# A change to a kernel

A Trainium2 kernel in raw Bass. Each change is traced through the code before it is run; then its result is given, and at the end why.

## The inputs

From the reference program:

~~~python
D_MODEL = 1024
BATCH = 1
SEQ = 256
DEPTH = 1
DEC_BATCH = 8
DEC_SEQ = 1
PAST_LEN = 2048
PAGE_SIZE = 128
MLA_HEADS = 8
Q_LORA = 256
KV_LORA = 128
QK_NOPE = 128
QK_ROPE = 64
V_HEAD = 128
ROPE_THETA = 10000.0
ATTN_SCALE = (QK_NOPE + QK_ROPE) ** -0.5
Q_BLOCK = 128
GLA_HEADS = 4
GLA_DK = 128
GLA_DV = 256
GLA_RANK = 16
GLA_TAU = 16.0
GLA_CHUNK = 64
N_MEM = 256
MEM_HEADS = 4
MEM_HEAD_DIM = 128
N_EXPERTS = 32
TOP_K = 4
D_FF = 1024
SWIGLU_LIMIT = 7.0
SWIGLU_ALPHA = 1.702
EPS = 1e-6
MLA_V_WIDTH = MLA_HEADS * V_HEAD
GLA_K_WIDTH = GLA_HEADS * GLA_DK
GLA_V_WIDTH = GLA_HEADS * GLA_DV
MEM_WIDTH = MEM_HEADS * MEM_HEAD_DIM
IN_SPLITS = (Q_LORA, KV_LORA, QK_ROPE, GLA_K_WIDTH, GLA_K_WIDTH, GLA_V_WIDTH, GLA_V_WIDTH, GLA_RANK, D_MODEL, D_MODEL)
D_IN = Q_LORA + KV_LORA + QK_ROPE + 2 * GLA_K_WIDTH + 2 * GLA_V_WIDTH + GLA_RANK + 2 * D_MODEL
kernel_name = "hybrid_mla_gla_moe_decode_step"
~~~

The reference program's inputs, by name, type and shape:

~~~text
x_prompt: float32 [1, 256, 1024]
x_sample: float32 [8, 1, 1024]
cache_kv_latent: float32 [1, 160, 128, 128]
cache_k_rope: float32 [1, 160, 128, 64]
state_gla: float32 [1, 8, 4, 128, 256]
cache_mem_k: float32 [1, 8, 256, 4, 128]
cache_mem_v: float32 [1, 8, 256, 4, 128]
page_table: int32 [8, 16]
mem_prompt: float32 [1, 256, 1024]
g_attn: float32 [1, 1024]
w_in: float32 [1, 1024, 5584]
g_q: float32 [1, 256]
g_kv: float32 [1, 128]
w_uq: float32 [1, 256, 1536]
w_uk: float32 [1, 128, 8, 128]
w_uv: float32 [1, 128, 8, 128]
w_a2: float32 [1, 16, 512]
b_a: float32 [1, 512]
g_gla: float32 [1, 256]
w_o_mla: float32 [1, 1024, 1024]
w_o_gla: float32 [1, 1024, 1024]
w_out: float32 [1, 1024, 1024]
g_mem: float32 [1, 1024]
w_mk: float32 [1, 1024, 512]
w_mv: float32 [1, 1024, 512]
g_cross: float32 [1, 1024]
w_mq: float32 [1, 1024, 512]
w_mo: float32 [1, 512, 1024]
g_ffn: float32 [1, 1024]
w_router: float32 [1, 1024, 32]
b_router: float32 [1, 32]
w_gate_up: float32 [1, 32, 1024, 2048]
b_gate_up: float32 [1, 32, 2048]
w_down: float32 [1, 32, 1024, 1024]
b_down: float32 [1, 32, 1024]
g_final: float32 [1024]
~~~

## The kernel

This version passes the check below. Parts that the changes do not touch are left out, as marked.

~~~python
from contextlib import ExitStack
import numpy as np
import concourse.bass as bass
from concourse import mybir
ALU = mybir.AluOpType
ACT = mybir.ActivationFunctionType
F32 = mybir.dt.float32
I32 = mybir.dt.int32
U32 = mybir.dt.uint32
AX = mybir.AxisListType.X
P = 128
D = 1024
KC = D // P
PROMPT, SAMPLE = 256, 8
T = PROMPT + SAMPLE
TILES = [(0, 128), (128, 128), (256, 8)]
H_MLA, NOPE, ROPE, LORA = 8, 128, 64, 128
H_GLA, DK, DV, CH = 4, 128, 256, 64
# ... lines 19 to 26 left out
ATTN_SCALE = float((NOPE + ROPE) ** -0.5)
# ... lines 28 to 34 left out
GAINS = {"g_attn": 0, "g_mem": 8, "g_cross": 16, "g_ffn": 24, "g_final": 32, "g_q": 40, "g_kv": 42, "g_gla": 43, "b_a": 45}
# ... lines 36 to 41 left out
N_CONST = sum(n for _, n in CONSTS.values())
KEPT = CONSTS["before"][0] + CONSTS["before"][1]
A_NORMED, A_TABLE = 19840, 19840 + KC * T
A_SMALL = A_TABLE + N_CONST - KEPT
MOE_END = 13352
ARENA = MOE_END + 3 * SLOT
assert A_SMALL + 896 + 1024 <= ARENA
def constants():
# ... lines 50 to 78 left out
    pick = np.zeros((8, 8, 32), f)
    for b in range(8):
        pick[b, b] = 1
# ... lines 82 to 92 stand in the diff
       + ["gg4", "gg5"] + [f"go{n}" for n in range(4)] + ["gg6", "gg7"]
       + [f"zm{c}" for c in range(8)] + [f"zg{c}" for c in range(5)] + ["spick"] + [f"zg{c}" for c in range(5, 8)]
# ... lines 95 to 97 left out
LI = {n: i for i, n in enumerate(LIN)}
# ... lines 99 to 105 stand in the diff
        + ["cwt"])
TI = {n: i for i, n in enumerate(TURN)}
RING = [("in_a", "kr"), ("uq", "qr3"), ("mk", "mk3"), ("mv", "mv1"), ("gv0", "gv3"), ("gq", "gq3"), ("gk", "gk3"), ("gv1", "gv7"),
# ... lines 109 to 112 left out
RING_SLOT = [0, 3, 1, 2, 0, 1, 2, 0, 1, 2, 0, 1, 2, 0, 1, 3, 1, 2, 0, 3, 1, 2, 0]
# ... lines 114 to 120 left out
def build(nc, ins, outs, consts, gains):
# ... lines 122 to 126 left out
    with ctx:
        sems = {}
        def S(name):
            if name not in sems:
                sems[name] = ctx.enter_context(nc.semaphore("s_" + name))
            return sems[name]
        def sb(name, n, dt=F32, p=P):
            return ctx.enter_context(nc.sbuf_tensor(name, [p, n], dt))
        B = [ctx.enter_context(nc.psum_tensor(f"bank{i}", [P, 512], F32)) for i in range(8)]
        TURN_BANKS, SCORE_BANK = [B[5], B[6]], B[7]
# ... lines 137 to 142 left out
        A = sb("arena", ARENA)
# ... lines 144 to 146 left out
        def con(name, p=P):
            o, n = CONSTS[name]
            return C[0:p, o:o + n] if o < KEPT else table[0:p, o - KEPT:o - KEPT + n]
        ident, ones = con("ident"), con("ones")
        def slot(n):
            if n < RING_SLOTS:
                return ring[:, n * SLOT:(n + 1) * SLOT]
            o = {6: MOE_END, 7: 0, 8: MOE_END + SLOT, 9: MOE_END + 2 * SLOT}[n]
            return A[:, o:o + SLOT]
        def view(o, n, b=None):
            v = A[:, o:o + n]
            return v if b is None else v.rearrange("p (a b) -> p a b", b=b)
        X = ring[:, 4 * SLOT:6 * SLOT]
# ... lines 160 to 172 left out
        def small(n, b=None):
            v = view(o[0], n, b)
            o[0] += n
# ... lines 176 to 183 stand in the diff
        KEYS_LATENT = [15408, 2048, 3072, 7328, 16432, 4160, 5184, A_SMALL + 896]
        KEYS_ROPE = [17456, 10496, 11008, 12608, 17968, 11552, 12064, 14816]
        KTl, KTr = [view(a, 1024) for a in KEYS_LATENT], [view(a, 512) for a in KEYS_ROPE]
        def both_halves(keys, at, j, rows, c, block):
            v = keys[j][rows, 32 * c:32 * c + 32]
            return bass.AP(v.tensor, v.offset, [list(v.ap[0]), [at[j + 4] - at[j], 2], [block, 8], [1, 32]])
        ukT = view(7328, 1024)
# ... lines 191 to 203 stand in the diff
        b_r = sb("b_router_sb", NE)
        def lin_bank(name):
            return B[LI[name] % 4]
        def turn_bank(name):
            return B[7] if name == "cwt" else TURN_BANKS[TI[name] % 2]
        def turn_sem(name):
# ... lines 210 to 215 stand in the diff
            eng.wait_ge(S("product_full"), LI[name] + 1)
# ... lines 217 to 221 left out
        def w_ready(eng, name):
            n = RI[name]
            eng.wait_ge(S(f"slot{RING_SLOT[n]}_loaded"), 16 * (len(before_in_slot(n)) + 1))
# ... lines 225 to 232 left out
        lat = [xview(1024 * i, 1024, 128) for i in range(4)]
        rop = [xview(4096 + 512 * i, 512) for i in range(4)]
        pv = xview(5408, 512, 128)
        o_past = xview(5920, 256, 128)
# ... lines 237 to 256 left out
        vs_tok = view(A_SMALL + 256, 256)
# ... lines 258 to 266 stand in the diff
                return [(v_tok[:, c, 512 * g:512 * g + 512], P, (0, 512))]
# ... lines 268 to 331 left out
        def hn_part(i):
            tt, g = ROWS[i]
            n = TILES[tt][1]
            src = row_bank(i)[0:n, :].rearrange("t (p k) -> t k p", k=KC)
# ... lines 336 to 339 left out
        def _(sp):
# ... lines 341 to 456 left out
            sp.wait_ge(S(f"slot{DOWN_SLOT[0]}_used"), npass * N_DOWN)
            r = GAINS["g_final"]
            sp.dma_start(g_rows, gains[r:r + KC, :].rearrange("(o c) p -> o (c p)", o=1).to_broadcast([P, D])).then_inc(S("g_rows"), 16)
            for tt, (t0, n) in enumerate(TILES):
                dst = y_prompt[0, t0:t0 + n, :] if tt < 2 else y_sample[:, 0, :]
# ... lines 462 to 464 left out
                sp.dma_start(dst, y_tok[0:n, tt, :]).then_inc(S("y_stored"), 16)
# ... lines 466 to 473 stand in the diff
            for g in range(4):
# ... lines 475 to 479 left out
            def store_state(b):
                pool.wait_ge(S("state_half"), 2 * b + 2)
# ... lines 482 to 488 stand in the diff
            pool.wait_ge(S("idx"), 2)
            pool.wait_ge(S("turn_full"), TI["m7"] + 1)
            for n in range(16):
# ... lines 492 to 494 left out
                if n == 7:
                    turned(pool, "ckvt")
                    turned(pool, "krt")
                    for tt, (t0, m) in enumerate(TILES):
                        dl = o_lat_p[0, 0, t0:t0 + m, :] if tt < 2 else o_lat_s[0, :, 0, :]
                        dr = o_rope_p[0, 0, t0:t0 + m, :] if tt < 2 else o_rope_s[0, :, 0, :]
                        pool.dma_start(dl, ckv_tok[0:m, tt, :]).then_inc(S("stored"), 16)
                        pool.dma_start(dr, kr_tok[0:m, tt, :]).then_inc(S("stored"), 16)
            for n in range(16):
# ... lines 504 to 508 left out
                if n == 7:
                    pool.wait_ge(S("mem_k_turned"), 1)
                    for a in range(4):
                        rows = slice(32 * a, 32 * a + 32)
                        pool.dma_start(o_memk_p[0, 0].rearrange("(x i) h d -> i h x d", i=32)[:, :, :, rows],
                                       mk_blocks[rows, :].rearrange("p (h x j) -> p h x j", h=H_MEM, x=8)).then_inc(S("mem_k_stored"), 16)
# ... lines 515 to 581 left out
        def _(pe):
            order = [0, 0]
            def open_bank(name):
                assert LIN[order[0]] == name, name
                order[0] += 1
                if LI[name] >= 4:
                    pe.wait_ge(S("product_out"), LI[name] - 3)
            def lin(name, parts, width, m=P):
                open_bank(name)
                for j, (l, r) in enumerate(parts):
                    mm = nc.tensor.matmul(lin_bank(name)[0:m, 0:width], l, r, start=(j == 0), stop=(j == len(parts) - 1))
                mm.then_inc(S("product_full"), 1)
            def turn(name, parts):
                assert TURN[order[1]] == name, name
                order[1] += 1
                i = TI[name]
                if i >= 2:
                    pe.wait_ge(turn_sem(name), i // 2)
                for at, src in parts:
                    k, m = src.shape[0], src.shape[-1]
                    r = src.base_partition()
                    mm = nc.tensor.transpose(turn_bank(name)[0:m, at:at + k], src, ident[r:r + k, r:r + k])
                mm.then_inc(S("turn_full"), 1)
# ... lines 605 to 652 left out
            def input_half(name, a, m, half):
# ... lines 654 to 662 left out
                if half == 1:
                    mm.then_inc(S("product_full"), 1)
# ... lines 665 to 680 left out
            for g in range(2):
# ... lines 682 to 688 stand in the diff
                turn(f"m{c}", [(128 * t, m_tok[:, t, c * P:(c + 1) * P]) for t in range(2)])
            lin_done(pe, "kr")
            lin("rotk", [(con("rot"), krT)], T)
# ... lines 692 to 700 left out
            for j in range(4):
# ... lines 702 to 707 left out
                mm.then_inc(S("product_full"), 1)
# ... lines 709 to 723 left out
            pe.wait_ge(S("q_copies"), 1)
            open_bank("qb")
            for c in range(4):
                nc.tensor.matmul(lin_bank("qb")[:, 64 * c:64 * c + 64], copies[:, P * c:P * c + P], big4[:, :, PROMPT:T], start=True, stop=True)
                mm = nc.tensor.matmul(lin_bank("qb")[:, 256 + 32 * c:288 + 32 * c], copies[:, P * c:P * c + P], q_pairs[:, :, PROMPT:T],
                                      start=True, stop=True)
# ... lines 730 to 762 stand in the diff
            past_scores(0)
            w_ready(pe, "mv")
            lin("mv0", [(memT[:, k, 0:P], w("mv", 8, 512)[:, k, :]) for k in range(KC)], 512)
# ... lines 766 to 768 left out
            open_bank("ga")
            for k in range(KC):
                rows = slice(32 * (k % 4), 32 * (k % 4) + 32)
# ... lines 772 to 791 stand in the diff
                        turn_last_rows(f"v{4 + g}", [gvT[:, 4 * g + j, T - 32:T] for j in range(4)])
                    for tt in range(2):
                        for g in range(2):
                            turn(f"v{2 * tt + g}", [(128 * j, gvT[:, 4 * g + j, P * tt:P * tt + P]) for j in range(4)])
            def values_up(h):
                w_ready(pe, "uv")
# ... lines 798 to 804 stand in the diff
                    for qb, cols in QUERY_BLOCKS:
                        nc.tensor.matmul(SCORE_BANKS[h % 2][:, cols], big4[:, h, qb * P:qb * P + P], ckvT[:, 0:(qb + 1) * P],
# ... lines 807 to 817 left out
            def unit_values(h):
# ... lines 819 to 821 left out
                nc.tensor.matmul(out[:, 0:P], ckv_tok[:, 0, :], t[:, 0, :], start=True, stop=True)
                nc.tensor.matmul(out[:, P:2 * P], ckv_tok[:, 0, :], t[:, 1, :], start=True, stop=False)
# ... lines 824 to 842 stand in the diff
                unit_turn(u)
# ... lines 844 to 848 left out
                turn_at_unit(u)
# ... lines 850 to 855 stand in the diff
                        lin_done(pe, "ol1")
# ... lines 857 to 868 left out
            def chunk_scores(tt):
# ... lines 870 to 876 left out
                mm.then_inc(S("product_full"), 1)
# ... lines 878 to 883 left out
            def chunk_products(h):
                for odd in range(2):
                    open_bank(f"kv{2 * h + odd}")
                for tt in range(2):
                    for odd in range(2):
                        rows = slice(CH * odd, CH * odd + CH)
# ... lines 890 to 913 left out
            for n in range(4):
                tt, pair = n // 2, n % 2
                open_bank(f"go{n}")
                for h in (2 * pair, 2 * pair + 1):
                    at = DV * (h % 2)
                    for odd in range(2):
                        rows = slice(CH * odd, CH * odd + CH)
# ... lines 921 to 1091 left out
            nc.tensor.matmul(ranks[:, 0:2 * NE], con("before"), take_wide[:, NE:3 * NE], start=False, stop=False)
            nc.tensor.matmul(ranks[:, 2 * NE:3 * NE], ones, take[:, 0, :], start=False, stop=True).then_inc(S("product_full"), 1)
# ... lines 1094 to 1288 left out
        def _(act):
            order = [0]
            steps = [0]
            def link(ins):
                steps[0] += 1
                ins.then_inc(S("act_step"), 1)
                act.wait_ge(S("act_step"), steps[0])
            def out(name, dst, func=ACT.Copy, m=P, width=T, src=None, **kw):
                assert LIN[order[0]] == name, name
                order[0] += 1
                lin_full(act, name)
                nc.scalar.activation(dst, lin_bank(name)[0:m, 0:width] if src is None else src, func, **kw).then_inc(S("product_out"), 1)
# ... lines 1301 to 1303 left out
            def turn_out(name, parts):
                assert TI[name] % 2 == 1, name
                act.wait_ge(S("turn_full"), TI[name] + 1)
                for dst, m, (a, b) in parts:
                    ins = nc.scalar.copy(dst, turn_bank(name)[0:m, a:b])
                ins.then_inc(S("turned_by_act"), 1)
# ... lines 1310 to 1338 left out
            for c in range(1, KC, 2):
                act.wait_ge(S("turn_full"), TI[f"m{c}"] + 1)
# ... lines 1341 to 1354 left out
                out(f"rot{j}", q_turned[:, j, :])
# ... lines 1356 to 1384 stand in the diff
            def early(*numbers):
                for n in numbers:
                    if n < len(EARLY):
                        group, c = EARLY[n][:2], int(EARLY[n][2])
# ... lines 1389 to 1402 stand in the diff
                if u == 1:
                    link(nc.scalar.activation(gb, gb, ACT.Exp, scale=-1.0))
                if u == 2:
                    nc.scalar.activation(gb, gb, ACT.Ln, bias=1.0).then_inc(S("softplus"), 1)
# ... lines 1407 to 1409 left out
                if u == 7:
                    nc.scalar.activation(ge[:, :, PROMPT:T], gla[:, :, PROMPT:T], ACT.Exp, scale=1.0 / 16).then_inc(S("decays"), 1)
# ... lines 1412 to 1414 left out
                if u == 9:
                    nc.scalar.activation(gb[:, :, 0:PROMPT], gb[:, :, 0:PROMPT], ACT.Exp, scale=-1.0 / 16).then_inc(S("k_factors"), 1)
# ... lines 1417 to 1420 left out
            def unit_exp(h):
                act.wait_ge(S("shifted"), h + 1)
                for qb, cols in QUERY_BLOCKS:
                    u = 2 * h + qb
                    ins = nc.scalar.activation(att[h % 2][:, cols], att[h % 2][:, cols], ACT.Exp, bias=nmx[:, u:u + 1],
                                               accum_out=nmx[:, 16 + u:17 + u])
# ... lines 1427 to 1429 left out
            for h in range(8):
# ... lines 1431 to 1444 left out
                for name in AT_UNIT.get(h, []):
                    i = int(name[2])
                    if name[:2] == "uv":
                        if i == 0:
                            act.wait_ge(S("mem_k_stored"), 64)
# ... lines 1450 to 1455 stand in the diff
            out("uv7", big3[:, 7, :])
            def outer_products(b):
                act.wait_ge(S(f"lat{b % 4}"), 16 * (8 + b // 4 + 1))
# ... lines 1459 to 1461 left out
                for half in range(2):
                    if b:
                        act.wait_ge(S("state_half"), 2 * b - 1 + half)
                    for h in (2 * half, 2 * half + 1):
                        ins = nc.scalar.activation(outer[half][:, DV * (h % 2):DV * (h % 2) + DV], v_wide[b % 4][:, DV * h:DV * h + DV], ACT.Copy,
                                                   scale=gkT[:, h, PROMPT + b:PROMPT + b + 1])
# ... lines 1468 to 1470 left out
            def chunk_product(n):
                h, odd = n // 2, n % 2
# ... lines 1473 to 1492 left out
            for n in range(4):
                tt, pair = n // 2, n % 2
                lin_full(act, f"go{n}")
                for j in range(2):
                    i = 2 * n + j
                    nc.scalar.activation(gla_out[:, i, 0:PROMPT], lin_bank(f"go{n}")[:, DV * j:DV * j + DV], ACT.Square,
                                         accum_out=gla_sum[:, i:i + 1]).then_inc(S("gla_squared"), 1)
# ... lines 1500 to 1505 left out
            for c in range(KC):
# ... lines 1507 to 1509 left out
                if c == 3:
                    for h in range(H_GLA):
                        if TI[f"gt{h}"] % 2:
                            act.wait_ge(S("turn_full"), TI[f"gt{h}"] + 1)
                            for j in range(2):
                                ins = nc.scalar.activation(gla_out[:, 2 * h + j, 0:PROMPT], turn_bank(f"gt{h}")[:, DV * j:DV * j + DV], ACT.Copy,
                                                           scale=gT[:, GAINS["g_gla"] + j:GAINS["g_gla"] + j + 1])
# ... lines 1517 to 1560 left out
            def probs_out(h):
                if TI[f"xp{h}"] % 2:
                    turn_out(f"xp{h}", [(xattT[h % 2].rearrange("p a b -> p (a b)"), P, (0, 512))])
# ... lines 1564 to 1677 left out
            def squares_of_rows(tt, g):
                i, n = 2 * tt + g, TILES[tt][1]
                act.wait_ge(S("sum_rows"), i + 1)
                nc.scalar.activation(y_junk[0:n, i, :], Y_BANK[tt][g][0:n, :], ACT.Square, scale=float(D ** -0.5),
                                     accum_out=y_mean[0:n, i:i + 1]).then_inc(S("sum_squared"), 1)
# ... lines 1683 to 1699 left out
        def _(dve):
            V = nc.vector
            steps = [0]
            def link(ins):
                steps[0] += 1
                ins.then_inc(S("dve_step"), 1)
                dve.wait_ge(S("dve_step"), steps[0])
            def turn_out(name, parts):
                assert TI[name] % 2 == 0, name
                dve.wait_ge(S("turn_full"), TI[name] + 1)
                for dst, m, (a, b) in parts:
                    ins = V.tensor_copy(dst, turn_bank(name)[0:m, a:b])
                ins.then_inc(S("turned_by_dve"), 1)
# ... lines 1713 to 1716 left out
            def scale_by_rms(k, src, dst, gain, nchunk, width, dim, rs, groups=1):
# ... lines 1718 to 1721 left out
                V.reciprocal(rs[:, :, 0:width], rs[:, :, 0:width]).then_inc(S("inverse"), 1)
# ... lines 1723 to 1727 left out
            def inverse_of_mean(heads):
                link(V.tensor_scalar(gla_scale[:, heads], gla_sum[:, heads], 1.0 / DV, EPS, ALU.mult, ALU.add))
                V.reciprocal(gla_scale[:, heads], gla_scale[:, heads]).then_inc(S("gla_inverse"), 1)
            def inverse_of_squares(k, dim, rs):
                dve.wait_ge(S("square_sums"), k - 1)
                link(V.tensor_scalar(rs, B[4][:, 0:T], 1.0 / dim, EPS, ALU.mult, ALU.add))
                V.reciprocal(rs, rs).then_inc(S("inverse"), 1)
# ... lines 1735 to 1737 left out
            def bc(v, shape):
                return v.to_broadcast(shape)
# ... lines 1740 to 1742 left out
            V.memset(w_a2_sb, 0.0).then_inc(S("cleared"), 1)
# ... lines 1744 to 1751 stand in the diff
                V.tensor_copy(h_T[:, c, :], X_BANK[c][:, 0:T]).then_inc(S("x_copied"), 1)
# ... lines 1753 to 1760 left out
            def input_out(name, dst):
                lin_full(dve, name)
                V.tensor_tensor(dst, lin_bank(name)[:, 0:T], rstd2[:, 0, :], ALU.mult).then_inc(S("product_out"), 1)
# ... lines 1764 to 1776 left out
            input_out("kr", krT)
# ... lines 1778 to 1784 stand in the diff
                    .then_inc(S("turned_by_dve"), 1)
# ... lines 1786 to 1790 left out
            V.tensor_tensor(krT, krT, rotk, ALU.add).then_inc(S("roped"), 1)
            scale_by_rms(4, ckvT[:, None, :], ckvT[:, None, :], "g_kv", 1, T, LORA, rstd)
            def turn_keys(n):
                j = n % 4
                if n >= 8:
                    dve.wait_ge(S("past_scores"), 1)
                dve.wait_ge(S(f"lat{j}"), 16 * (n // 4 + 1))
                V.transpose(KTl[n % 8], flat(lat[j]))
                dve.wait_ge(S(f"rope{j}"), 16 * (n // 4 + 1))
                V.transpose(KTr[n % 8], rop[j]).then_inc(S("keys_turned"), 1)
            turn_keys(0)
# ... lines 1802 to 1808 stand in the diff
            link(V.tensor_tensor(q_turned, q_turned, bc(con("sin")[:, None, :], [P, 4, T]), ALU.mult))
            V.tensor_tensor(q_pairs, q_pairs, q_turned, ALU.add).then_inc(S("roped"), 1)
# ... lines 1811 to 1813 left out
            V.tensor_tensor(own_lat[:, :, 0:8], big4[:, :, PROMPT:T].rearrange("p h b -> p b h"), bc(ckvT[:, PROMPT:T, None], [P, 8, 8]), ALU.mult)\
                .then_inc(S("q_sample"), 1)
            for odd in range(2):
                half = slice(64 * odd, 64 * odd + 64)
                V.tensor_tensor(own_rope[half, :, odd:8:2], q_pairs[half, :, PROMPT:T].rearrange("p j b -> p b j"),
# ... lines 1819 to 1865 stand in the diff
                    dve.wait_ge(S("turn_full"), TI[f"pt{h - 2}"] + 1)
# ... lines 1867 to 1885 left out
            def recurrence_step(u):
# ... lines 1887 to 1892 left out
                if u in (6, 7):
                    dve.wait_ge(S("cumulated"), 4)
                    for h in (2 * u - 12, 2 * u - 11):
                        bh = gb[:, h, 0:PROMPT].rearrange("p (c t) -> p c t", c=NCH)
                        V.tensor_tensor(gtmp[:, h, 0:PROMPT].rearrange("p (c t) -> p c t", c=NCH), bc(bh[:, :, CH - 1:CH], [P, NCH, CH]), bh,
                                        ALU.subtract).then_inc(S("to_chunk_end"), 1)
# ... lines 1899 to 1916 left out
            unit_scores(1)
# ... lines 1918 to 1928 stand in the diff
                    lin_done(dve, "mk3")
                    V.transpose(mk_blocks, flat(memk)).then_inc(S("mem_k_turned"), 1)
                if h % 2 and h < 7:
                    unit_scores(h + 1)
                    unit_scores(h + 2)
                    unit_probs(h + 1)
# ... lines 1935 to 1940 stand in the diff
                t = PROMPT + b
# ... lines 1942 to 1959 left out
            V.tensor_tensor(AT3, AT3, bc(con("upto")[:, None, :], [P, 8, CH]), ALU.mult).then_inc(S("gla_scores"), 1)
# ... lines 1961 to 2077 left out
                V.tensor_scalar(xs_stat[:, 0:1], xshift[:, 8:9], -1.0, None, ALU.mult).then_inc(S("product_out"), 1)
# ... lines 2079 to 2269 left out
    arrays, ins = {}, []
# ... lines 2271 to 2274 left out
    rows = np.concatenate([np.ascontiguousarray(inputs[name]).reshape(-1, P) for name in GAINS])
# ... lines 2276 to 2284 left out
~~~

## The check

Each version is built for the chip and then run in the instruction-level simulator with its race detector on. The run must end, and the outputs must be finite and agree with the reference within bounds. A version can fail by a data race, a semaphore race, a deadlock, NaN or inf, wrong values, a read of memory that it has not written, or a refusal by the build. The simulator fills memory that was never written with NaN and refuses most reads of bytes that still belong to an earlier tile.

## Change 1, to the kernel above

~~~diff
--- before.py
+++ after.py
@@ -82,11 +82,11 @@
     put("pick", pick.reshape(8, 256))
     return c
 EARLY = [f"gv{c}" for c in range(4)] + [f"gq{h}" for h in range(4)] + [f"gk{h}" for h in range(4)] + [f"gv{c}" for c in range(4, 8)]
-AT_UNIT = {0: ["pv0"], 2: ["pv1"], 3: ["ol0"], 4: ["pv2"], 6: ["pv3"], 7: ["ol1"] + [f"uv{h}" for h in range(7)]}
-TURN_AT_UNIT = {1: ["P1_0", "P1_1"], 2: ["P1_2", "P1_3"], 7: [f"v{n}" for n in (4, 5, 0, 1, 2, 3)]}
+AT_UNIT = {0: ["pv0"], 2: ["pv1", "pw0", "pw1"], 3: ["ol0"], 4: ["pv2"], 6: ["pv3"], 7: ["ol1"] + [f"uv{h}" for h in range(7)]}
+TURN_AT_UNIT = {1: ["pm0", "pm1"], 7: [f"v{n}" for n in (4, 5, 0, 1, 2, 3)]}
 LIN = (["cq0", "cq1", "ckv", "kr", "rotk", "mk0"]
        + [f"qn{h}" for h in range(8)] + [f"qr{j}" for j in range(4)] + [f"rot{j}" for j in range(4)]
-       + [f"ql{h}" for h in range(8)] + ["mk1", "qb", "own0", "own1", "rep0", "rep1", "mk2", "mk3", "mv0", "mv1"]
+       + [f"ql{h}" for h in range(8)] + ["mk1", "qb", "own0", "own1", "mk2", "mk3", "mv0", "mv1"]
        + ["ga"] + EARLY[0:2] + [f"la{h}" for h in range(4)]
        + [n for h in range(8) for n in EARLY[2 + 2 * h:4 + 2 * h] + AT_UNIT.get(h, []) + [f"att{h}"]]
        + ["uv7", "gg0", "A0", "A1", "gg1", "gg2"] + [f"kv{n}" for n in range(4)] + ["gg3"] + [f"kv{n}" for n in range(4, 8)]
@@ -99,7 +99,7 @@
 NORM_CHUNKS = {3: 2, 4: 1, 1: 1}
 BY_CHUNK = ()
 TURN = (["gains0", "gains1", "uk0", "uk1"] + [f"m{c}" for c in range(8)]
-        + ["ckvt", "krt"] + [f"P0_{c}" for c in range(4)]
+        + ["ckvt", "krt"]
         + [n for h in range(8) for n in [f"pt{h}"] + TURN_AT_UNIT.get(h, [])]
         + ["ko0", "ko1"] + [f"gt{h}" for h in range(4)]
         + ["xp0", "xp1", "xm", "xp2", "xp3"]
@@ -176,8 +176,7 @@
             return v
         cq, ckvT, krT, rotk = small(2 * T, T), small(T), small(T), small(T)
         rstd = small(T, T)
-        past_max = small(4, 2)
-        past_bias, past_sum, past_own, past_inv = (small(2) for _ in range(4))
+        past_stat, past_bias = small(4), small(2)
         ckv_tok, kr_tok = small(384, 128), small(192, 64)
         gla_sum, gla_scale = small(9), small(9)
         assert o[0] <= 14816
@@ -191,13 +190,19 @@
         mk_blocks = view(7328, 1024)
         own_lat, own_rope = (view(18480 + 256 * i, 256).rearrange("p (b k) -> p b k", k=32) for i in range(2))
         copies = view(1024, 512)
-        own_rows = view(19248, 256, 128)
-        pages = view(19504, 24)
-        idx = A[:, 19528:19544].bitcast(U32).rearrange("p (i b) -> p i b", i=2)
-        past = slot(3).rearrange("p (g n) -> p g n", g=2)
-        q_blocks = past[:, 1, :].rearrange("p (g n) -> p g n", g=2)[:, :, 0:768].rearrange("p g (c j k) -> p g c j k", c=6, j=4)
-        PAST_BANKS = [B[4], B[5], B[6], B[7]]
-        exps = view(19728, 4)
+        own_scores = view(19248, 64)
+        page_numbers, pages = view(19504, 16), view(19520, 16)
+        idx = A[:, 19536:19568].bitcast(U32).rearrange("p (r i b) -> p r i b", r=2, i=2)
+        q_blocks = slot(3)[:, 0:1536].rearrange("p (c b n) -> p c b n", c=6, b=8)
+        past = [slot(3)[:, 1536:2048], slot(3)[:, 0:512]]
+        past_turned = slot(3)[:, 512:1024]
+        past_wide = slot(3)[:, 2048:4096].rearrange("p (k n) -> p k n", n=32)
+        PAST_BANK = [B[4], B[7]]
+        past_row = view(A_SMALL + 896, 1024)
+        row_maxima, row_sums_of, joint_max, joint_part, joint_total, joint_weight = (
+            past_row[0:1, a:a + n] for a, n in ((0, 256), (256, 256), (512, 64), (576, 320), (896, 64), (0, 256)))
+        past_weight, own_spread, own_weight = view(14816, 2), view(14820, 64), view(14884, 64)
+        head_pattern, past_pick = view(14948, 32), view(14980, 64, 32)
         w_r, w_ga, w_a2_sb = view(A_SMALL, 256), view(A_SMALL + 256, 128), view(A_SMALL + 384, 512)
         ga = view(18816, T)
         w_ga_wide = view(A_SMALL + 256, 144)
@@ -210,6 +215,13 @@
             return S("turned_by_dve" if TI[name] % 2 == 0 else "turned_by_act")
         def turned(eng, name):
             eng.wait_ge(turn_sem(name), TI[name] // 2 + 1)
+        def wide_past_queries(a):
+            rows = slice(32 * a, 32 * a + 32)
+            bank = lin_bank("qb")[rows, :]
+            pairs = [(q_blocks[rows, 0:4, :, 8 * a:8 * a + 8], bank[:, 0:256].rearrange("p (c h b) -> p c b h", c=4, b=8))]
+            for odd in range(2):
+                pairs.append((q_blocks[rows, 4:6, :, 8 * a + odd:8 * a + 8:2], bank[:, 256 + 64 * odd:320 + 64 * odd].rearrange("p (c j b) -> p c b j", c=2, b=8)))
+            return pairs
         def lin_done(eng, name):
             eng.wait_ge(S("product_out"), LI[name] + 1)
         def lin_full(eng, name):
@@ -258,9 +270,9 @@
         v_wide = [slot(3)[:, 1024 * i:1024 * i + 1024] for i in range(4)]
         v_rows = nc.dram_tensor("v_rows", (SAMPLE, H_GLA * DV), F32, kind="Internal").ap()
         def row_parts(name):
-            if name[0] == "P":
-                c = int(name[3])
-                return [(past[:, 1, 512 * c:512 * c + 512], P, (0, 512))]
+            if name[0:2] == "pm":
+                g = int(name[2])
+                return [(row_maxima[:, P * g:P * g + P], 1, (0, P)), (row_sums_of[:, P * g:P * g + P], 1, (P, 2 * P))]
             n = int(name[1])
             c, g = n // 2, n % 2
             if n < 4:
@@ -466,8 +478,12 @@
             sp.wait_ge(S("y_stored"), 48)
         @block.gpsimd
         def _(pool):
-            pool.dma_start(pages[0:16, 0:8].bitcast(I32), page_table.rearrange("b j -> j b"), allow_slow_non_contiguous=True)\
+            pool.dma_start(page_numbers[0:16, 0:8].bitcast(I32), page_table.rearrange("b j -> j b"), allow_slow_non_contiguous=True)\
                 .then_inc(S("pages_loaded"), 16)
+            for b in range(8):
+                j, g = b % 4, b // 4
+                pool.dma_start(page_numbers[4 * j:4 * j + 4, 8 + 4 * g:12 + 4 * g].bitcast(I32), page_table[b].rearrange("(m k) -> k m", m=4),
+                               allow_slow_non_contiguous=True).then_inc(S("pages_loaded"), 16)
             pool.wait_ge(S("x_loaded"), 48)
             pool.dma_start(w_ga.rearrange("p (c n) -> p c n", c=KC), w_cols(w_in, C_GA, 16)).then_inc(S("small_loaded"), 16)
             pool.wait_ge(S("cleared"), 2)
@@ -482,7 +498,7 @@
                 pool.dma_start(o_state_s[0, b].rearrange("h k v -> k h v"), st_buf[b % NST]).then_inc(S(f"state_out{b % NST}"), 16)
             def gather_past(n, with_rope):
                 j = n % 4
-                off = bass.IndirectOffsetOnAxis(ap=idx[:, n // 4 % 2, 4 * (n // 8) + j:4 * (n // 8) + j + 1], axis=0)
+                off = bass.IndirectOffsetOnAxis(ap=idx[:, 0 if with_rope else 1, n // 4 % 2, 4 * (n // 8) + j:4 * (n // 8) + j + 1], axis=0)
                 pool.indirect_dma_start(lat[j].rearrange("p a b -> p (a b)"), None, lat_rows, off).then_inc(S(f"lat{j}"), 16)
                 if with_rope:
                     pool.indirect_dma_start(rop[j], None, rope_rows, off).then_inc(S(f"rope{j}"), 16)
@@ -682,7 +698,7 @@
                 turn(f"uk{g}", [(128 * j, wuk[:, (4 * g + j) * 128:(4 * g + j + 1) * 128]) for j in range(4)])
             pe.wait_ge(S("pages"), 1)
             pe.wait_ge(S("const_loaded"), 16)
-            nc.tensor.matmul(SCORE_BANK[:, 0:8], con("spread", 16), pages[0:16, 8:16], start=True, stop=True).then_inc(S("page_rows"), 1)
+            nc.tensor.matmul(SCORE_BANK[:, 0:16], con("spread", 16), pages[0:16, :], start=True, stop=True).then_inc(S("page_rows"), 1)
             norm(3, squares, 2, T)
             pe.wait_ge(S("mem_scaled"), 1)
             for c in range(KC):
@@ -730,33 +746,22 @@
             mm.then_inc(S("product_full"), 1)
             pe.wait_ge(S("q_sample"), 3)
             for g in range(2):
-                lin(f"own{g}", [(v[:, 4 * g:4 * g + 4, :].rearrange("p b k -> p (b k)"), ones[:, 0:1]) for v in (own_lat, own_rope)], 1)
+                lin(f"own{g}", [(ones[:, 0:1], v[:, 4 * g:4 * g + 4, :].rearrange("p b k -> p (b k)")) for v in (own_lat, own_rope)], P, 1)
             turned(pe, "ckvt")
-            for g in range(2):
-                open_bank(f"rep{g}")
-                for j in range(4):
-                    mm = nc.tensor.matmul(lin_bank(f"rep{g}")[32 * j:32 * j + 32, 0:P], con("pick", 8)[:, 32 * (4 * g + j):32 * (4 * g + j) + 32],
-                                          ckv_tok[0:8, 2, :], start=True, stop=True)
-                mm.then_inc(S("product_full"), 1)
             def past_scores(g):
                 pe.wait_ge(S("keys_turned"), 8 * g + 8)
+                rows = slice(0, P)
                 for c in range(6):
                     for j in range(4):
-                        for a in range(4):
-                            rows = slice(32 * a, 32 * a + 32)
-                            keys = both_halves(KTl, KEYS_LATENT, j, rows, c, 128) if c < 4 else both_halves(KTr, KEYS_ROPE, j, rows, c - 4, 64)
-                            mm = nc.tensor.matmul(PAST_BANKS[a][32 * j:32 * j + 32, :].rearrange("p (i t k) -> p i t k", i=2, t=8),
-                                                  q_blocks[rows, g, c, j, :], keys, start=(c == 0), stop=(c == 5))
+                        keys = both_halves(KTl, KEYS_LATENT, j, rows, c, 128) if c < 4 else both_halves(KTr, KEYS_ROPE, j, rows, c - 4, 64)
+                        mm = nc.tensor.matmul(PAST_BANK[g][32 * j:32 * j + 32, :].rearrange("p (i t k) -> p i t k", i=2, t=8),
+                                              q_blocks[:, c, 4 * g + j, :], keys, start=(c == 0), stop=(c == 5))
                 mm.then_inc(S("past_scores"), 1)
             def early(*numbers):
                 for n in numbers:
                     if n < len(EARLY):
                         group, at = [("gv0", 0), ("gq", 4), ("gk", 8), ("gv1", 12)][n // 4]
                         project([EARLY[n]], group, 8, 512, n_T, first=128 * (n - at))
-            def turn_probs(g):
-                pe.wait_ge(S("past_exp"), g + 1)
-                for c in range(4):
-                    turn(f"P{g}_{c}", [(128 * t, past[:, g, 512 * c + 128 * t:512 * c + 128 * t + 128]) for t in range(4)])
             lin_done(pe, "qb")
             turned(pe, "krt")
             project(["mk2", "mk3"], "mk", 8, 512, memT, NMEM, first=2 * P)
@@ -772,20 +777,16 @@
                 mm = nc.tensor.matmul(lin_bank("ga")[rows, 0:T], w_ga_wide[:, 16 * k:16 * k + 32], n_T[:, k, :], start=(k < 4), stop=(k >= 4))
             mm.then_inc(S("product_full"), 1)
             early(0)
-            pe.wait_ge(S("past_copied"), 4)
             past_scores(1)
             early(1)
             lin_done(pe, "mk3")
-            pe.wait_ge(S("past_copied"), 8)
-            turn_probs(0)
             lin_done(pe, "ga")
             for h in range(H_GLA):
                 lin(f"la{h}", [(w_a2_sb[:, 128 * h:128 * h + 128], ga)], T)
             def turn_at_unit(u):
-                if u in (1, 2):
-                    pe.wait_ge(S("past_exp"), 2)
-                    for c in (2 * u - 2, 2 * u - 1):
-                        turn(f"P1_{c}", [(128 * t, past[:, 1, 512 * c + 128 * t:512 * c + 128 * t + 128]) for t in range(4)])
+                if u == 1:
+                    for g in range(2):
+                        turn(f"pm{g}", [(P * i, past_stat[:, 2 * g + i:2 * g + i + 1]) for i in range(2)])
                 if u == 7:
                     lin_done(pe, "gv7")
                     for g in range(2):
@@ -798,7 +799,7 @@
                 lin(f"uv{h}", [(w("uv", 1, 1024)[:, 0, 128 * h:128 * h + 128], big2[:, h, :])], T)
             def pair_scores(k):
                 if k == 0:
-                    pe.wait_ge(S("past_copied"), 8)
+                    pe.wait_ge(S("past_exp"), 2)
                 else:
                     pe.wait_ge(S("scores_read"), 2 * k)
                 for h in (2 * k, 2 * k + 1):
@@ -824,19 +825,24 @@
                 nc.tensor.matmul(out[:, P:2 * P], ckv_tok[:, 1, :], t[:, 2, :], start=False, stop=True).then_inc(S("product_full"), 1)
             def past_values(i):
                 open_bank(f"pv{i}")
-                turned(pe, f"P{i // 2}_2")
-                turned(pe, f"P{i // 2}_3")
-                for j in range(4):
-                    pe.wait_ge(S(f"lat{j}"), 16 * (5 + i))
+                pe.wait_ge(S("past_spread"), i // 2 + 1)
+                for a in range(4):
+                    pe.wait_ge(S(f"lat{a}"), 16 * (5 + i))
                 for t in range(8):
-                    a = 1024 * (i % 2) + 128 * t
-                    for j in range(4):
-                        mm = nc.tensor.matmul(lin_bank(f"pv{i}")[32 * j:32 * j + 32, 0:128], past[:, i // 2, a + 32 * j:a + 32 * j + 32],
-                                              lat[j][:, t, :], start=(t == 0), stop=(t == 7))
+                    for a in range(4):
+                        mm = nc.tensor.matmul(lin_bank(f"pv{i}")[32 * a:32 * a + 32, 0:128], past_wide[:, 4 * (8 * (i % 2) + t) + a, :],
+                                              lat[a][:, t, :], start=(t == 0), stop=(t == 7))
                 mm.then_inc(S("product_full"), 1)
+            def past_weights():
+                pe.wait_ge(S("past_joined"), 1)
+                open_bank("pw0")
+                for g in range(2):
+                    mm = nc.tensor.matmul(lin_bank("pw0")[:, g:g + 1], joint_weight[:, P * g:P * g + P], ones[0:1, 0:1], start=True, stop=True)
+                mm.then_inc(S("product_full"), 1)
+                lin("pw1", [(ones[0:1, 0:8], own_weight[0:1, :])], 64, 8)
             def past_out(g):
                 pe.wait_ge(S("o_past"), g + 1)
-                lin(f"ol{g}", [(o_past[:, g, :], ident.rearrange("p (j k) -> p j k", k=32)[:, :, 0:8])], 32)
+                lin(f"ol{g}", [(o_past[:, g, :], past_pick[:, g, :]), (ckv_tok[0:8, 2, :], own_spread[0:8, 32 * g:32 * g + 32])], 32)
             pair_scores(0)
             for u in range(8):
                 early(2 + 2 * u)
@@ -850,6 +856,8 @@
                 for name in AT_UNIT.get(u, []):
                     if name[:2] == "pv":
                         past_values(int(name[2]))
+                    elif name == "pw0":
+                        past_weights()
                     elif name == "ol0":
                         past_out(0)
                     elif name[:2] == "uv":
@@ -1356,29 +1364,23 @@
             for h in range(H_MLA):
                 out(f"ql{h}", big4[:, h, :])
             out("mk1", memk[:, 1, :], width=NMEM)
+            lin_full(act, "qb")
+            act.wait_ge(S("q_copies"), 2)
+            act.wait_ge(S("q_sample"), 3)
+            for dst, src in wide_past_queries(2) + wide_past_queries(3):
+                ins = nc.scalar.copy(dst, src)
+            ins.then_inc(S("q_sample"), 1)
             order[0] += 1
             lin_done(act, "qb")
             for g in range(2):
-                out(f"own{g}", past_max[:, g, 1:2], width=1)
-            for g in range(2):
-                out(f"rep{g}", own_rows[:, g, :], width=P)
+                out(f"own{g}", own_scores[0:1, 32 * g:32 * g + 32].rearrange("p (j h) -> p j h", h=8), scale=ATTN_SCALE,
+                    src=lin_bank(f"own{g}")[0:1, 0:P].rearrange("p (j k) -> p j k", k=32)[:, :, 0:8])
             def past_exp(g):
                 act.wait_ge(S("past_bias"), g + 1)
-                nc.scalar.activation(past_own[:, g:g + 1], past_max[:, g, 1:2], ACT.Exp, bias=past_bias[:, g:g + 1], scale=ATTN_SCALE)
-                nc.scalar.activation(past[:, g, :], past[:, g, :], ACT.Exp, bias=past_bias[:, g:g + 1], scale=ATTN_SCALE,
-                                     accum_out=past_sum[:, g:g + 1]).then_inc(S("past_exp"), 1)
-            def probs_out(g):
-                for c in range(4):
-                    if TI[f"P{g}_{c}"] % 2:
-                        turn_out(f"P{g}_{c}", [(past[:, g, 512 * c:512 * c + 512], P, (0, 512))])
-            def past_scores_out(g):
-                act.wait_ge(S("past_scores"), g + 1)
-                for a in range(4):
-                    dst = past[:, g, :].rearrange("p (x a k) -> p a x k", a=4, k=32)[:, a]
-                    nc.scalar.copy(dst, PAST_BANKS[a][:].rearrange("p (x k) -> p x k", k=32)).then_inc(S("past_copied"), 1)
+                nc.scalar.activation(past[g], PAST_BANK[g][:], ACT.Exp, bias=past_bias[:, g:g + 1], scale=ATTN_SCALE,
+                                     accum_out=past_stat[:, 2 * g + 1:2 * g + 2]).then_inc(S("past_exp"), 1)
             for h in (2, 3):
                 out(f"mk{h}", memk[:, h, :], width=NMEM)
-            past_scores_out(0)
             past_exp(0)
             out("mv0", memv[:, 0, :], width=512)
             out("mv1", memv[:, 1, :], width=512)
@@ -1389,14 +1391,16 @@
                         dst = {"gv": gvT, "gq": gqT, "gk": gkT}[group]
                         out(EARLY[n], dst[:, c, :], scale=float(DK ** -0.5) if group == "gq" else 1.0)
             out("ga", ga)
-            past_scores_out(1)
+            act.wait_ge(S("past_scores"), 2)
             early(0)
             early(1)
-            probs_out(0)
+            past_exp(1)
             for h in range(4):
                 out(f"la{h}", gla[:, h, :], ACT.Identity, bias=gT[:, GAINS["b_a"] + h:GAINS["b_a"] + h + 1])
-            past_exp(1)
             def decay_step(u):
+                if u == 4:
+                    act.wait_ge(S("past_shifted"), 1)
+                    nc.scalar.activation(joint_part, joint_part, ACT.Exp).then_inc(S("past_exp"), 1)
                 if u == 0:
                     lin_done(act, "la3")
                     link(nc.scalar.activation(gb, gla, ACT.Abs))
@@ -1450,6 +1454,10 @@
                         out(name, big3[:, i, :])
                     elif name[:2] == "pv":
                         out(name, pv[:, i, :], width=P)
+                    elif name == "pw0":
+                        out(name, past_weight, width=2)
+                    elif name == "pw1":
+                        out(name, own_spread[0:8, :], m=8, width=64)
                     elif name == "ol0":
                         past_rows_out(0)
                 out(f"att{h}", big2[:, h, 0:PROMPT], width=PROMPT)
@@ -1744,8 +1752,8 @@
             dve.wait_ge(S("units_loaded"), 16)
             V.tensor_copy(copies.rearrange("p (c a k) -> p c a k", c=4, a=4), bc(ident.rearrange("p (c o k) -> p c o k", c=4, o=1), [P, 4, 4, 32]))\
                 .then_inc(S("q_copies"), 1)
-            dve.wait_ge(S("pages_loaded"), 16)
-            V.tensor_copy(pages[0:16, 8:16], pages[0:16, 0:8].bitcast(I32)).then_inc(S("pages"), 1)
+            dve.wait_ge(S("pages_loaded"), 144)
+            V.tensor_copy(pages[0:16, :], page_numbers[0:16, :].bitcast(I32)).then_inc(S("pages"), 1)
             turn_out("gains0", [(gT[:, 0:32], P, (0, 32))])
             for c in range(KC):
                 dve.wait_ge(S("x_gained"), c + 1)
@@ -1778,7 +1786,7 @@
             turn_out("uk0", [(ukT[:, 0:512], P, (0, 512))])
             dve.wait_ge(S("page_rows"), 1)
             for i in range(2):
-                V.tensor_scalar(idx[:, i, :], SCORE_BANK[:, 0:8], con("within")[:, i:i + 1], 2.0, ALU.add, ALU.mult).then_inc(S("idx"), 1)
+                V.tensor_scalar(idx[:, :, i, :], SCORE_BANK[:, 0:16].rearrange("p (r b) -> p r b", r=2), con("within")[:, i:i + 1], 2.0, ALU.add, ALU.mult).then_inc(S("idx"), 1)
             for c in range(0, KC, 2):
                 dve.wait_ge(S("turn_full"), TI[f"m{c}"] + 1)
                 V.tensor_scalar(memT[:, c, :], turn_bank(f"m{c}")[:, 0:NMEM], gT[:, GAINS["g_mem"] + c:GAINS["g_mem"] + c + 1], None, ALU.mult)\
@@ -1802,7 +1810,8 @@
             turn_keys(1)
             turn_out("ckvt", [(flat(ckv_tok)[:, 0:256], P, (0, 256)), (ckv_tok[0:8, 2, :], 8, (256, 384))])
             lin_full(dve, "qr3")
-            link(V.memset(q_blocks, 0.0))
+            V.memset(q_blocks, 0.0).then_inc(S("q_copies"), 1)
+            dve.wait_ge(S("q_copies"), 2)
             turn_keys(2)
             lin_done(dve, "rot3")
             V.tensor_tensor(q_pairs, q_pairs, bc(con("cos")[:, None, :], [P, 4, T]), ALU.mult)
@@ -1819,47 +1828,70 @@
                                 bc(krT[half, PROMPT:T, None], [64, 8, 4]), ALU.mult).then_inc(S("q_sample"), 1)
             lin_done(dve, "mk1")
             lin_full(dve, "qb")
-            for g in range(2):
-                V.tensor_copy(q_blocks[:, g, 0:4, :, 0:8], lin_bank("qb")[:, 0:256].rearrange("p (c h b) -> p c b h", c=4, b=8)[:, :, 4 * g:4 * g + 4, :])
-                for odd in range(2):
-                    ins = V.tensor_copy(q_blocks[:, g, 4:6, :, odd:8:2],
-                                        lin_bank("qb")[:, 256 + 64 * odd:320 + 64 * odd].rearrange("p (c j b) -> p c b j", c=2, b=8)[:, :, 4 * g:4 * g + 4, :])
-            ins.then_inc(S("product_out"), 1)
+            for dst, src in wide_past_queries(0) + wide_past_queries(1)[:2]:
+                V.tensor_copy(dst, src)
+            dve.wait_ge(S("q_sample"), 4)
+            V.tensor_copy(*wide_past_queries(1)[2]).then_inc(S("product_out"), 1)
             for n in range(4, 8):
                 turn_keys(n)
             V.tensor_tensor(n_T, n_T, bc(rstd2, [P, KC, T]), ALU.mult).then_inc(S("normed"), 1)
-            def past_offset(g):
-                lin_done(dve, f"own{g}")
-                dve.wait_ge(S("past_maxed"), g + 1)
-                link(V.tensor_reduce(past_bias[:, g:g + 1], past_max[:, g, :], AX, ALU.max, negate=True))
-                V.tensor_scalar(past_bias[:, g:g + 1], past_bias[:, g:g + 1], ATTN_SCALE, None, ALU.mult).then_inc(S("past_bias"), 1)
-            def probs_out(g):
-                for c in range(4):
-                    if TI[f"P{g}_{c}"] % 2 == 0:
-                        turn_out(f"P{g}_{c}", [(past[:, g, 512 * c:512 * c + 512], P, (0, 512))])
-            def past_total(g):
+            def past_maximum(g):
+                dve.wait_ge(S("past_scores"), g + 1)
+                link(V.tensor_reduce(past_stat[:, 2 * g:2 * g + 1], PAST_BANK[g][:], AX, ALU.max))
+                V.tensor_scalar(past_bias[:, g:g + 1], past_stat[:, 2 * g:2 * g + 1], -ATTN_SCALE, None, ALU.mult).then_inc(S("past_bias"), 1)
+            def past_spread(g):
                 dve.wait_ge(S("past_exp"), g + 1)
-                link(V.tensor_tensor(past_sum[:, g:g + 1], past_sum[:, g:g + 1], past_own[:, g:g + 1], ALU.add))
-                V.reciprocal(past_inv[:, g:g + 1], past_sum[:, g:g + 1]).then_inc(S("past_inv"), 1)
+                if g:
+                    lin_full(dve, "pv1")
+                link(V.transpose(past_turned, past[g]))
+                for j in range(4):
+                    rows = slice(32 * j, 32 * j + 32)
+                    ins = V.tensor_copy(past_wide[rows, :, 8 * j:8 * j + 8], past_turned[rows, :].rearrange("p (k h) -> p k h", h=8))
+                ins.then_inc(S("past_spread"), 1)
+                dve.wait_ge(S("past_spread"), g + 1)
+            def over_blocks(v):
+                return v.rearrange("p (x a h) -> p x h a", a=4, h=8)
+            def per_block(v):
+                return v.rearrange("p (x a h) -> p x a h", a=4, h=8)
+            def joint(v):
+                return bc(v.rearrange("p (x o h) -> p x o h", o=1, h=8), [1, 8, 4, 8])
+            def past_join():
+                turned(dve, "pm0")
+                turned(dve, "pm1")
+                lin_done(dve, "own1")
+                link(V.tensor_scalar(row_maxima, row_maxima, ATTN_SCALE, None, ALU.mult))
+                link(V.tensor_reduce(joint_max.rearrange("p (x h) -> p x h", h=8), over_blocks(row_maxima), AX, ALU.max))
+                link(V.tensor_tensor(joint_max, joint_max, own_scores[0:1, :], ALU.max))
+                V.tensor_tensor(per_block(joint_part[:, 0:256]), per_block(row_maxima), joint(joint_max), ALU.subtract)
+                V.tensor_tensor(joint_part[:, 256:320], own_scores[0:1, :], joint_max, ALU.subtract).then_inc(S("past_shifted"), 1)
+            def past_weights():
+                dve.wait_ge(S("past_exp"), 3)
+                link(V.tensor_tensor(row_sums_of, row_sums_of, joint_part[:, 0:256], ALU.mult))
+                link(V.tensor_reduce(joint_total.rearrange("p (x h) -> p x h", h=8), over_blocks(row_sums_of), AX, ALU.add))
+                link(V.tensor_tensor(joint_total, joint_total, joint_part[:, 256:320], ALU.add))
+                link(V.reciprocal(joint_total, joint_total))
+                for g in range(2):
+                    V.tensor_tensor(joint_weight[:, P * g:P * g + P].rearrange("p (a j h) -> p j a h", a=4, j=4), per_block(joint_part[:, 0:256])[:, 4 * g:4 * g + 4],
+                                    joint(joint_total)[:, 4 * g:4 * g + 4], ALU.mult)
+                V.tensor_tensor(own_weight[0:1, :], joint_part[:, 256:320], joint_total, ALU.mult).then_inc(S("past_joined"), 1)
+                V.tensor_reduce(head_pattern, ident.rearrange("p (j e) -> p e j", j=4), AX, ALU.add)
             def past_out(g):
                 lin_done(dve, f"pv{2 * g + 1}")
-                dve.wait_ge(S("past_inv"), g + 1)
-                link(V.scalar_tensor_tensor(out=o_past[:, g, :], in0=own_rows[:, g, :], scalar=past_own[:, g:g + 1], in1=pv[:, 2 * g, :],
-                                            op0=ALU.mult, op1=ALU.add))
-                link(V.tensor_tensor(o_past[:, g, :], o_past[:, g, :], pv[:, 2 * g + 1, :], ALU.add))
-                V.tensor_scalar(o_past[:, g, :], o_past[:, g, :], past_inv[:, g:g + 1], None, ALU.mult).then_inc(S("o_past"), 1)
-            def past_maximum(g):
-                dve.wait_ge(S("past_copied"), 4 * g + 4)
-                V.tensor_reduce(past_max[:, g, 0:1], past[:, g, :], AX, ALU.max).then_inc(S("past_maxed"), 1)
+                if g == 0:
+                    lin_done(dve, "pw1")
+                    for i in range(2):
+                        V.tensor_scalar(past_pick[:, i, :], head_pattern, past_weight[:, i:i + 1], None, ALU.mult)
+                    V.tensor_tensor(own_spread[0:8, :].rearrange("p (b h) -> p b h", h=8), own_spread[0:8, :].rearrange("p (b h) -> p b h", h=8),
+                                    bc(ident[0:8, 0:8, None], [8, 8, 8]), ALU.mult)
+                V.tensor_tensor(o_past[:, g, :], pv[:, 2 * g, :], pv[:, 2 * g + 1, :], ALU.add).then_inc(S("o_past"), 1)
+            V.memset(past_wide, 0.0)
             for n in range(8, 12):
                 turn_keys(n)
             past_maximum(0)
-            past_offset(0)
             for n in range(12, 16):
                 turn_keys(n)
-            probs_out(0)
             past_maximum(1)
-            past_offset(1)
+            past_spread(0)
             def unit_scores(h):
                 dve.wait_ge(S("scores"), h + 1)
                 if h >= 2:
@@ -1918,11 +1950,12 @@
             unit_probs(0)
             unit_probs(1)
             for h in range(8):
-                if h == 3:
-                    past_total(0)
-                    past_total(1)
                 if h in (3, 7):
                     past_out(h // 7)
+                if h == 3:
+                    past_spread(1)
+                if h == 2:
+                    past_weights()
                 unit_turned(h)
                 if h == 0:
                     dve.wait_ge(S("past_scores"), 2)
@@ -1935,6 +1968,8 @@
                     unit_probs(h + 2)
                 recurrence_step(2 * h)
                 rows_of_unit(h)
+                if h == 1:
+                    past_join()
                 recurrence_step(2 * h + 1)
             def sample_step(b):
                 st = st_buf[b % NST]
~~~

### Trace

1. Hunks in order.
   - Name lists: AT_UNIT[2] gains pw0, pw1; LIN loses rep0, rep1; TURN loses eight P names and gains pm0, pm1 at unit 1.
   - Views: new `past_stat`, `own_scores`, page columns, `idx` with a row axis, and `q_blocks`, `past`, `past_turned`, `past_wide` in slot 3. `past_row` sits at A_SMALL+896, small operands at 14816 to 15044.
   - New `wide_past_queries`; `row_parts` rewritten.
   - Pool: eight more page DMAs; the second gather uses row 1 of `idx`.
   - PE: 16-column page matmul, transposed own products, full-K scores in B[4] and B[7], pm turns, pw0/pw1, new ol.
   - ACT: half of the qb copies, `past_exp` straight from PSUM, a joint exp at decay step 4.
   - DVE: page conversion, memsets, spread, join, weights, new `past_out`.

2. Page numbers. The first DMA fills columns 0:8; DMA b fills rows 4j..4j+3, columns 8+4g..11+4g. All 16×16 cells get a writer. The total is 16 + 8·16 = 144, which `wait_ge(S("pages_loaded"), 144)` demands in full. `idx` needs 2·2·8 = 32 words, 19536 to 19568.

3. Does row 1 match the spread keys? "(m k) -> k m" puts page 4m+k of sample 4g+j in row 4j+k, column 8+4g+m. If `spread` maps partition p to row p//8 (its definition is left out), `lat[a]` partition 32j+k holds sample j, key block a. `past_turned[32j+k, 32x+8a+h]` holds its probability, copied to `past_wide[32j+k, 4x+a, 8j+h]`. `past_values` uses k-index 4(8(i%2)+t)+a with `lat[a]`, giving row 32a+8j+h. The indices agree.

4. Queries. `q_blocks` is 6·8·32 = 1536 columns. For a = 0 its first source is 4×8×8; the odd sources are 2×8×4 into stride-2 columns. DVE takes quadrants 0 and 1 of the qb bank, ACT 2 and 3. The Trainium skill (PSUM) says different quadrants of one bank may be accessed together, so no bank conflict. The memset raises `q_copies` to 2, awaited by both engines. `q_sample` reaches 3 from DVE and 4 from ACT only after ACT waited for 3. DVE waits for 4 before releasing qb, so PE sees all four blocks.

5. Scores. For c = 0 and c = 5 the start and stop flags act per output quadrant 32j; the zeroed off-diagonal blocks separate the four key blocks. g=0 uses B[4], g=1 uses B[7], so the removed `past_copied` wait is not needed between them. DVE reads the maximum before `past_bias`; ACT reads after it. `pair_scores(0)` waits `past_exp` 2, hence after both readers.

6. Slot 3 overlaps. `past[0]` at 1536 misses `q_blocks`. `past[1]` and `past_turned` lie inside it; ACT waits `past_scores` 2 and DVE passes `past_maximum(1)` before `past_spread(0)`. `past_spread(1)` rewrites `past_wide` after `lin_full(dve, "pv1")`, and the zero columns are untouched. The zeroing memset precedes `past_maximum(0)`, whose link waits on a later DVE instruction.

7. Turn counts. pt0=14, pt1=15, pm0=16, pm1=17, pt2=18. Removing eight names and adding two keeps later parity. pm0 is DVE's ninth even turn, pm1 ACT's ninth odd turn; `turned` asks for 9. `past_stat` is ready for PE through `past_exp` 2. The evacuation loop is `rows_of_unit`, whose body is left out; `row_parts` supplies its operands.

8. Join. Row index 128g+32j+8a+h is (x a h) with x=4g+j. `joint_max` spans 64, `joint_part` 320 (576 to 896), total ends at 960 within 1024. `joint_weight` reuses the maxima after `past_shifted`. Dependent steps are linked. `past_row` and 14816 replace KTl[7] and KTr[7], last read by `past_scores(1)`, finished before these writes. Other views of those words are left out.

9. Deadlock at unit 2? PE pw0 waits `past_joined`; DVE `past_weights` waits `past_exp` 3; ACT raises that in `decay_step(4)`, which waits `past_shifted`, raised by DVE at h=1. A cycle would need ACT to output pw0 before `decay_step(4)`. The call is not printed, but the loop's printed tail is AT_UNIT outputs then att, so the calls lie ahead of it. DVE's h=2 `past_weights` comes before `unit_turned(2)`, and PE's pm turns need only unit 1. No printed cycle.

10. Weights and output. pw0 gives a [128,1] column per g in order (a j h), matching `o_past` rows. `head_pattern` has a one at p%32, so `past_pick` sums the four blocks into column 8j+h. pw1 broadcasts own weights to eight partitions; the identity mask keeps row b's eight columns, and the second ol matmul adds its `ckv_tok` row. The 32 columns keep the old (j h) order. `own_scores` is scaled once, in ACT, and the maxima once, in `past_join`.

11. Bank numbers. Two names leave and two arrive at unit 2, so bank indices shift by two only in between, and `open_bank` still waits four products back. PE's handling of the name "pw1" passes the printed branches without action; the end of that chain is left out.

12. Same-engine read of `head_pattern`. It is written by `V.tensor_reduce(...)` with no increment at h=2 and read at h=3 in `past_out`. `past_joined` precedes the reduce, so the pw1 wait does not cover it. Between them stand `unit_turned(2)` and recurrence steps 4 and 5, bodies left out. The Trainium skill (VectorE) says one intervening DVE op removed the stale read measured, and `unit_turned(2)` at least falls between. Whether a self-wait stands there is not printed; this stays the open risk.

13. Weighing: values, counts and slot reuse close on printed lines. The riskiest new access is the `past[1]` and `past_turned` overlay on `q_blocks`, closed by `past_scores` 2. The unseen wait for `head_pattern` and the reused key words leave some chance of a data race. The forecast is a pass.

Verdict before the run: it passes the check (chance of passing: 68 in 100).

### Result

The version failed with a data race.

~~~text
RaceCondition: Single-core race (core 0)
READ(arena) without proper synchronization with prior op WRITE(arena) which is DVE instruction #147, but this READ is only synchronized with DVE instructions through #146.
Prior Instruction I-5523 : DVE TensorReduce out=[dt.float32@arena_set+14948:[[25640, 128], [1, 32]]] in=[dt.float32@consts_sb_set:[[449, 128], [1, 32], [32, 4]]] op=AluOpType.add axis=AxisListType.X 
Current Instruction I-5532 : DVE TensorScalarPtr wait:S[s_product_out]>=57 out=[dt.float32@arena_set+14980:[[25640, 128], [1, 32]]] in=[dt.float32@arena_set+14948:[[25640, 128], [1, 32]], dt.float32@arena_set+14816:[[25640, 128], [1, 1]]] op0=AluOpType.mult reverse0=False op1=AluOpType.bypass reverse1=False apply_transpose=False is_tensor_scalar_addr=False is_scalar_tensor_tensor=False is_tensor_tensor_scan=False negate_second_output=False 
~~~

## Trying a fix

Step 12 names this fault. DVE instruction #147 is the `head_pattern` reduce at 14948; the read in I-5532 waits only for `s_product_out` 57, which covers DVE through #146, the `past_joined` multiply. Issuing the reduce before that multiply brings it under the existing chain.

~~~diff
--- before.py
+++ after.py
@@ -1874,6 +1874,6 @@
                     V.tensor_tensor(joint_weight[:, P * g:P * g + P].rearrange("p (a j h) -> p j a h", a=4, j=4), per_block(joint_part[:, 0:256])[:, 4 * g:4 * g + 4],
                                     joint(joint_total)[:, 4 * g:4 * g + 4], ALU.mult)
+                V.tensor_reduce(head_pattern, ident.rearrange("p (j e) -> p e j", j=4), AX, ALU.add)
                 V.tensor_tensor(own_weight[0:1, :], joint_part[:, 256:320], joint_total, ALU.mult).then_inc(S("past_joined"), 1)
-                V.tensor_reduce(head_pattern, ident.rearrange("p (j e) -> p e j", j=4), AX, ALU.add)
             def past_out(g):
                 lin_done(dve, f"pv{2 * g + 1}")
~~~

The reduce now precedes the increment of `past_joined`, which PE awaits before pw0 and pw1, so DVE's `lin_done(dve, "pw1")` covers it. No count, address or instruction total changes, and the reduce reads only constants. The printed dependent steps nearby already carry links or semaphores. The remaining risk is a second fault hidden behind this one, in the new `ol0` and `ol1` products or in left-out later uses of the small words; a pass is likely. Chance of passing: 82 in 100.

The patched version passed the check.

The pass confirms that the existing `past_joined` chain now covers the `head_pattern` write, and the check found no second fault; the patched version was not run on a chip. The patch cures the fault with no added wait. A `link` round the reduce in its old place would also do.

## Why change 1 failed

The deciding rule comes from the message: queue order alone does not synchronize a DVE read with an earlier DVE write. A wait covers the DVE instructions up to the one whose completion it traces back to. Before the change neither `head_pattern` nor its read existed, so nothing had to protect them.

Harm on a chip is unclear. The Trainium skill on VectorE calls unsynchronized same-engine read-after-write unsafe, but reports that one intervening DVE op removed the stale reads it measured.

The trace in hindsight. Step 12 reached the exact pair and rightly left it open whether a self-wait stands between, but it took comfort from "one intervening DVE op removed the stale read measured". That is an observation on silicon, not a synchronization, and the check here includes a race detector. The kernel's `link`, which increments `dve_step` and waits on it, points to the requirement.

Step 8's "Dependent steps are linked" was too broad for `past_weights`, where this write, read later in `past_out`, is not linked. Step 13 ranked the overlay of `past[1]` and `past_turned` on `q_blocks` as riskiest and forecast a pass, although step 12 had left its question open. The recounts of 144 page increments, of `pm0` at turn 16 and of 960 words within 1024 hold, and the patched version leaves them as they were.

To carry over. When a DVE write is placed after the instruction that carries the last increment and a later DVE instruction reads it, check which instruction's completion the reader's waits trace back to; an intervening operation is not a wait to the race detector.
